# A change to a kernel

A Trainium2 kernel in Tile. Each change is traced through the code before it is run; then its result is given, and at the end why.

## The inputs

From the reference program:

~~~python
D_MODEL = 1024
BATCH = 1
SEQ = 2048
DEPTH = 2
DEC_BATCH = 8
DEC_SEQ = 4
PAST_LEN = 16384
PAGE_SIZE = 128
N_MIXERS = 2
N_CHUNK_LAYERS = (DEPTH + 1) // 2
N_SSM_LAYERS = DEPTH // 2
CHUNK = 128
EXP_A = 2 * D_MODEL
N_GROUPS_A = 8
GROUP_DIM_A = EXP_A // N_GROUPS_A
EXP_B = D_MODEL
SSM_GROUP = 16
N_GROUPS_B = EXP_B // SSM_GROUP
STATE_P = 64
DT_MIN = 1e-3
DT_MAX = 1e-1
EPS = 1e-6
kernel_name = "hybrid_chunk_gmlp_s5_decode_step"
_drawn_inputs = setup_inputs
def setup_inputs(seed: int = 0) -> dict:
    key = jax.random.key(seed)
    ks = jax.random.split(key, 28)
    f32 = jnp.float32
    nrm = lambda k, s, sc: jax.random.normal(k, s, f32) * sc
    na, nb = N_CHUNK_LAYERS, N_SSM_LAYERS
    n_idx = jnp.arange(STATE_P, dtype=f32)
    return {
        "x_prompt": nrm(ks[0], (BATCH, SEQ, D_MODEL), 1.0),
        "x_sample": nrm(ks[1], (DEC_BATCH, DEC_SEQ, D_MODEL), 1.0),
        "state_ssm_re": nrm(ks[2], (nb, DEC_BATCH, N_GROUPS_B, STATE_P), 0.3),
        "state_ssm_im": nrm(ks[3], (nb, DEC_BATCH, N_GROUPS_B, STATE_P), 0.3),
        "norm_pre": 1.0 + nrm(ks[4], (DEPTH, D_MODEL), 0.02),
        "norm_post": 1.0 + nrm(ks[5], (DEPTH, D_MODEL), 0.02),
        "w_in_a": nrm(ks[6], (na, D_MODEL, 3 * EXP_A), D_MODEL ** -0.5),
        "ln_v_g": 1.0 + nrm(ks[7], (na, EXP_A), 0.02),
        "ln_v_b": nrm(ks[8], (na, EXP_A), 0.01),
        "w_s": nrm(ks[9], (na, N_GROUPS_A, CHUNK, CHUNK), CHUNK ** -0.5),
        "b_s": 1.0 + nrm(ks[10], (na, N_GROUPS_A, CHUNK), 0.1),
        "w_out_a": nrm(ks[11], (na, EXP_A, D_MODEL), EXP_A ** -0.5),
        "w_in_b": nrm(ks[12], (nb, D_MODEL, 2 * EXP_B), D_MODEL ** -0.5),
        "a_re": -0.5 + nrm(ks[13], (nb, N_GROUPS_B, STATE_P), 0.01),
        "a_im": jnp.pi * n_idx + nrm(ks[14], (nb, N_GROUPS_B, STATE_P), 0.01),
        "log_dt": jax.random.uniform(ks[15], (nb, N_GROUPS_B), f32, math.log(DT_MIN), math.log(DT_MAX)),
        "b_re": nrm(ks[16], (nb, N_GROUPS_B, STATE_P, SSM_GROUP), (2 * SSM_GROUP) ** -0.5),
        "b_im": nrm(ks[17], (nb, N_GROUPS_B, STATE_P, SSM_GROUP), (2 * SSM_GROUP) ** -0.5),
        "c_re": nrm(ks[18], (nb, N_GROUPS_B, SSM_GROUP, STATE_P), (2 * STATE_P) ** -0.5),
        "c_im": nrm(ks[19], (nb, N_GROUPS_B, SSM_GROUP, STATE_P), (2 * STATE_P) ** -0.5),
        "d_skip": nrm(ks[20], (nb, EXP_B), 1.0),
        "w_glu1": nrm(ks[21], (nb, EXP_B, EXP_B), EXP_B ** -0.5),
        "b_glu1": nrm(ks[22], (nb, EXP_B), 0.01),
        "w_glu2": nrm(ks[23], (nb, EXP_B, EXP_B), EXP_B ** -0.5),
        "b_glu2": nrm(ks[24], (nb, EXP_B), 0.01),
        "w_out_b": nrm(ks[25], (nb, EXP_B, D_MODEL), EXP_B ** -0.5),
    }
def setup_inputs(seed=0):
    import zlib
    import numpy as np
    out = dict(_drawn_inputs(seed))
    spreads = {}
    factors = {'ln_v_g': 8.027, 'ln_v_b': 16.198, 'a_re': 14.847, 'b_glu1': 6.123, 'b_glu2': 21.65}
    for name, (base, spread) in spreads.items():
        noise = np.random.default_rng([zlib.crc32(name.encode()), seed]).standard_normal(out[name].shape)
        drawn = base * np.exp(spread * noise) if base else spread * noise
        out[name] = __import__('jax').numpy.asarray(drawn.astype(out[name].dtype))
    for name, factor in factors.items():
        out[name] = (out[name] * factor).astype(out[name].dtype)
    return out
~~~

## The kernel

This version passes the check below. Parts that the changes do not touch are left out, as marked.

~~~python
from contextlib import ExitStack, contextmanager
import numpy as np
import concourse.bass as bass
import concourse.tile as tile
from concourse import mybir
F32 = mybir.dt.float32
F32R = mybir.dt.float32r
I32 = mybir.dt.int32
AF = mybir.ActivationFunctionType
ALU = mybir.AluOpType
PSUM = bass.MemoryType.PSUM
MUL, ADD, SUB = ALU.mult, ALU.add, ALU.subtract
D = 1024
EXP = 2048
NB = 4
TB = 512
NS = 32
TX = TB + NS
AL = 512
TXP = 640
# ... lines 21 to 25 left out
J = L // 2
KO = (0, 4, 1, 5, 2, 6, 3, 7)
EPS = 1e-6
class Trunk:
    def __init__(self, tc, I, O):
        self.tc, self.nc, self.I, self.O = tc, tc.nc, I, O
        self.ctx = ExitStack()
        self.stk = None
        self.pin = False
        self.prez = []
    def pool(self, name, bufs=1, **kw):
        return self.tc.tile_pool(name=name, bufs=bufs, reuse_waits="tile", **kw)
# ... lines 38 to 42 left out
    def bank(self):
        return self.ps.tile([128, 512], F32, tag="mm", name="mm", bufs=8 - self.na)
    def aux(self):
        return self.ps.tile([128, 512], F32, tag="aux", name="aux", bufs=self.na)
    def mm(self, out, lhsT, rhs, start, stop):
        self.nc.tensor.matmul(out, lhsT, rhs, start=start, stop=stop)
    def mm3(self, out, a, b, first, last):
        self.mm(out, a[0], b[0], first, False)
        self.mm(out, a[0], b[1], False, False)
        self.mm(out, a[1], b[0], False, last)
    def split(self, hi, lo, src, e=None):
        self.nc.scalar.copy(hi, src)
        return (e or self.nc.vector).tensor_tensor(lo, src, hi.bitcast(F32), SUB)
# ... lines 56 to 63 left out
        st = self.wst.tile([128, n], F32, tag="wst", name="wst")
# ... lines 65 to 67 left out
        hi = pool.tile([128, n], F32R, tag="whi", name="whi", align_bytes=AL)
        lo = pool.tile([128, n], F32R, tag="wlo", name="wlo", align_bytes=AL)
        self.lastv = self.split(hi, lo, st)
        return hi.rearrange(pat, **kw), lo.rearrange(pat, **kw)
    def behind(self):
        return self.tc.issue_after(self.lastv.ins)
    def later(self, out, src):
        with self.tc.issue_after(self.last.ins):
            self.nc.sync.dma_start(out, src)
# ... lines 77 to 82 left out
        for _ in range(3):
# ... lines 84 to 93 left out
        for src in srcs:
# ... lines 95 to 98 left out
    def prep(self, xs, P, gbc, hn, col, stk=None):
# ... lines 100 to 102 left out
        ms = self.sm.tile([128, 4], F32, tag="ms", name="ms")[:P, :n]
        for i, x in enumerate(xs):
            for h in range(2):
                j = self.xp.tile([128, 512], mybir.dt.bfloat16, tag="junk", name="junk", bufs=1)[:P]
# ... lines 107 to 127 left out
    def evac(self, o, h, bk, st):
        self.nc.scalar.copy(o[:, h * 512:h * 512 + 512], bk)
        self.nc.vector.bn_stats(st[:, h], bk)
    def post(self, os, sts, P, gbc, res, dst, fast=False, sq=False):
        nc = self.nc
        n = len(os)
        mv = self.sm.tile([128, 4, 2], F32, tag="mv", name="mv")[:P, :n]
        ms = self.sm.tile([128, 4], F32, tag="ms", name="ms")[:P, :n]
        xs = []
        for i in range(n):
            x = self.xp.tile([128, D], F32, tag="x", name="xr")[:P]
            self.later(x, res[i])
            xs.append(x)
            if not sq:
                nc.vector.bn_aggr(mv[:, i], sts[i])
        if sq:
            nc.vector.tensor_tensor(ms, sts[:, 0], sts[:, 1], ADD)
            nc.vector.tensor_scalar(ms, ms, 1.0 / D, None, MUL)
        else:
            nc.vector.tensor_tensor(ms, mv[:, :, 0], mv[:, :, 0], MUL)
            nc.vector.tensor_tensor(ms, ms, mv[:, :, 1], ADD)
        rs = self.rstd(ms, P, n)
        for i, o in enumerate(os):
            nc.vector.scalar_tensor_tensor(o, o, rs[:, i:i + 1], gbc[:P], MUL, MUL)
            (nc.vector if fast else nc.gpsimd).tensor_tensor(xs[i], xs[i], o, ADD)
            (nc.scalar if fast == 1 else nc.gpsimd).dma_start(dst[i], xs[i])
            yield
    def consts(self):
        nc, I = self.nc, self.I
# ... lines 157 to 160 left out
        nc, I = self.nc, self.I
# ... lines 162 to 173 left out
        g = c.tile([128, D], F32, tag="gpost", name="gpost")
        self.later(g, self.I["gpost"][i:i + 1, :].to_broadcast([128, D]))
        return g
    def consts_a2(self, c, tmp):
        nc, I = self.nc, self.I
        self.gpost = self.load_gpost(c, 0)
# ... lines 180 to 184 left out
        for nm, P in (("p", 128), ("s", NS)):
# ... lines 186 to 193 left out
            bs = tmp.tile([128, 8, 128], F32, tag="x", name="bsbc")[:, :, :P]
# ... lines 195 to 197 left out
            for h0 in range(0, 8, hs):
                b = self.aux()
                self.mm(b[:, :hs * P], self.one, ws[:, h0:h0 + hs, :].rearrange("p h t -> p (h t)"), True, True)
                for h in range(h0, h0 + hs):
                    for e in range(2):
                        db = 2 * h + e
# ... lines 204 to 207 left out
    def mm_sample(self, out, st, w, first, last):
        self.mm(out, st, w[0], first, False)
        self.mm(out, st, w[1], False, last)
    def fold_sample(self, dst, b):
        nc = self.nc
        nc.scalar.copy(dst, b[32:64, :])
        nc.vector.tensor_tensor(dst, dst, b[0:32, :], ADD)
    def v_phase(self, b, hn, hook=None, uhook=None):
        nc, I = self.nc, self.I
        smp = b == NB - 1
        self.vq = []
        st = self.sm.tile([128, 4, 4, 6], F32, tag="vst", name="vst")
        if smp:
            self.vs = self.smp.tile([128, EXP], F32, name="vs")
            nc.gpsimd.memset(self.vs, 0.0)
            sts = self.smp.tile([NS, 4, 6], F32, name="vsts")
        for n in range(4):
            bk = [self.bank() for _ in range(4 + smp)]
            for kp in range(4):
# ... lines 227 to 229 left out
                for kk in range(2):
                    k = kp * 2 + kk
                    wk = (w[0][:, kk], w[1][:, kk])
# ... lines 233 to 256 left out
        mv = self.sm.tile([128, 4, 2], F32, tag="vmv", name="vmv")
# ... lines 258 to 263 left out
        self.vst = (mv, rs)
        self.norm_v(0)
    def cv_out(self, h):
        nc, I = self.nc, self.I
        c = slice(h * D, h * D + D)
        cv = self.xp.tile([128, D], F32, tag="x", name="cv")[:NS]
        for op, r in ((MUL, "lngr"), (ADD, "lnbr")):
            gb = self.xp.tile([128, D], F32, tag="x", name="gb")[:NS]
            nc.gpsimd.dma_start(gb, I[r][:, c].to_broadcast([NS, D]))
            nc.vector.tensor_tensor(cv, self.vs[:NS, c] if op == MUL else cv, gb, op)
        nc.gpsimd.dma_start(self.O["cv"][:, c], cv)
    def norm_v(self, n):
        mv, rs = self.vst
        for i in range(4):
            v = self.vq[n][:, i]
            self.nc.vector.tensor_scalar(v, v, mv[:, i, 0:1], rs[:, i:i + 1], SUB, MUL)
    def cols(self, b):
        return [(0, TB)] if b < NB - 1 else [(0, 256), (256, TX - 256)]
    def fmajor(self, w, hn, cols, ks=range(8)):
        bk = [self.bank() for _ in cols]
        for k in ks:
            for (c, n), o in zip(cols, bk):
                self.mm3(o[:, :n], (w[0][:, k], w[1][:, k]),
                         (hn[:, 0, k, c:c + n], hn[:, 1, k, c:c + n]), k == ks[0], k == ks[-1])
        return bk
    def spill(self, b, q):
        with self.tc.issue_after(self.last.ins):
            self.nc.sync.dma_start(self.gat[b // 2][4 * q:4 * q + 4].rearrange("k p x -> p k x"),
                                   self.gq[q][:, :, :TB])
    def spill_sum(self, b, k):
        t = self.gs.tile([128, 512], F32, tag="gs", name="gd", align_bytes=AL)
        g = lambda k: self.gq[k // 4][:, k % 4, :TB]
        with self.behind():
# ... lines 297 to 314 stand in the diff
        hi = pool.tile([128, 1024], F32R, tag="whi", name="whi", align_bytes=AL)
        lo = pool.tile([128, 1024], F32R, tag="wlo", name="wlo", align_bytes=AL)
        self.nc.sync.dma_start(hi.bitcast(F32), src[:, 0])
        self.last = self.nc.sync.dma_start(lo.bitcast(F32), src[:, 1])
        return [x.rearrange("p (a b) -> p a b", a=2) for x in (hi, lo)]
    def uz_phase(self, b, hn, hook=None):
        nc, I = self.nc, self.I
        smp = b == NB - 1
        cols = self.cols(b)
        self.gq = []
        for db in range(16):
            if hook:
                hook(db)
            if b % 2 == 0 and db in (6, 10, 14):
# ... lines 329 to 335 stand in the diff
            gt = self.gq[-1][:, db % 4]
            wu = self.weight(I["wuz"][db, :, 0], (8, 128))
            u = self.fmajor(wu, hn, cols)
            wz = self.weight(I["wuz"][db, :, 1], (8, 128))
            z = self.fmajor(wz, hn, cols)
            a = self.tmp.tile([128, TX], F32, tag="a", name="a")
# ... lines 342 to 344 left out
            vq = self.vq[db // 4]
            if db % 4 == 1 and db < 12:
                self.norm_v(db // 4 + 1)
            if smp and db in (2, 4):
                self.cv_out(db // 2 - 1)
            d0 = (db % 4) * 128
            s = self.bank()
            for i in range(4):
                self.mm(s[:, i * 128:i * 128 + 128], vq[:, i, d0:d0 + 128], self.wsp[:, db // 2], True, True)
            s3 = s.rearrange("p (i t) -> p i t", i=4)
            g3 = gt[:, 0:TB].rearrange("p (i t) -> p i t", i=4)
            R = self.Rp[:, db:db + 1, :].to_broadcast([128, 4, 128])
            nc.vector.scalar_tensor_tensor(g3, s3, self.lng[:, db:db + 1], R, MUL, ADD)
            n = TB
            if smp:
                s2 = self.bank()[:, :NS]
                self.mm(s2, self.vs[:, db * 128:db * 128 + 128], self.wss[:, db // 2], True, True)
                nc.vector.scalar_tensor_tensor(gt[:, TB:TX], s2, self.lng[:, db:db + 1], self.Rs[:, db], MUL, ADD)
                n = TX
            nc.vector.tensor_tensor(gt[:, :n], gt[:, :n], a[:, :n], MUL)
            if b == 0 and db > 3:
                self.cpow(db - 4)
            elif b == 1:
                n = 12 + db + db // 4
# ... lines 369 to 371 left out
            elif b == 2:
                if db == 0:
                    tb2 = self.tc.tile_pool(name="tb2", bufs=2, reuse_waits="tile")
                    p2 = tb2.__enter__()
                if db % 2 == 0:
                    self.bpow(p2, db // 2)
                if db == 15:
                    tb2.__exit__(None, None, None)
    def tmajor(self, nk, src, smp, wsrc, emit, last=False, hook=None):
        for h in range(2):
            bk = [self.bank() for _ in range(4 + smp)]
            inner = last and h == 1
            ws = []
            for kp in range(nk // 2):
                if hook:
                    hook(h * (nk // 2) + kp)
                w = self.weight(wsrc[h, kp], (2, 512))
                ws += [(w[0][:, kk], w[1][:, kk]) for kk in range(2)]
                if not inner:
                    for k in (2 * kp, 2 * kp + 1):
                        s, ss = src(k)
                        f, l = k == 0, k == nk - 1
                        for i in range(4):
                            c = slice(i * 128, i * 128 + 128)
                            self.mm3(bk[i], (s[:, 0, c], s[:, 1, c]), ws[k], f, l)
                        if smp:
                            self.mm_sample(bk[4][:64, :], ss, ws[k], f, l)
            if inner:
                if smp:
                    for k in range(nk):
                        self.mm_sample(bk[4][:64, :], src(k)[1], ws[k], k == 0, k == nk - 1)
                    emit(h, bk[4], 4)
                for i in range(4):
                    c = slice(i * 128, i * 128 + 128)
                    for k in range(nk):
                        s = src(k)[0]
                        self.mm3(bk[i], (s[:, 0, c], s[:, 1, c]), ws[k], k == 0, k == nk - 1)
                    emit(h, bk[i], i)
# ... lines 410 to 424 stand in the diff
                t, kp, c = held
                b11, b12, b22, b21 = (t[:, i] for i in range(4))
                with self.behind():
                    v.tensor_tensor(b11, b12, b11, SUB)
# ... lines 429 to 435 stand in the diff
        nc, I = self.nc, self.I
        v = nc.vector
        smp = s == 1
        oc = self.oc = self.tc.tile_pool(name="oc", bufs=2, reuse_waits="tile")
        p = oc.__enter__()
        top = [self.vg.tile([128, 2, D], F32, tag="vg", name="oq", align_bytes=AL) for _ in range(2)]
        bot = [p.tile([128, 2, D], F32, tag="oq", name="oq") for _ in range(2)]
        T, B = ([o[i // 2][:, i % 2] for i in range(4)] for o in (top, bot))
        if smp:
            os_ = self.xp.tile([128, D], F32, tag="x", name="os")[:NS]
        sts = self.sm.tile([128, 4, 4, 6], F32, tag="vst", name="ost")[:, 0].rearrange("p i x -> p (i x)")
        sts = sts[:, 0:16].rearrange("p (h i) -> p h i", h=2)
        if smp:
            st_s = self.sm.tile([128, 2, 6], F32, tag="ost4", name="ost")
        pend = []
        def squares():
            for r, h, i, x in pend:
                j = self.xp.tile([128, 512], mybir.dt.bfloat16, tag="junk", name="junk", bufs=1)
                nc.scalar.activation(j, x, AF.Square, accum_out=sts[:, h, 4 * r + i:4 * r + i + 1])
            pend.clear()
        c0, c1 = slice(0, 512), slice(512, 1024)
        gq = self.gq
        g = lambda k, c=slice(0, TB): gq[k // 4][:, k % 4, c]
        sc = slice(TB, TX)
        def even(k, src=None):
            t = p.tile([128, 512], F32, tag="ge", name="ge", bufs=4)
            self.later(t, (self.gat if src is None else src)[s][k])
            return t
        def s3(k):
            t = even(k)
            v.tensor_tensor(t, t, g(k), SUB)
            v.tensor_tensor(g(k), g(k), g(k + 8), ADD)
            return t
        def s2(k):
            t = even(k)
            v.tensor_tensor(t, g(k), t, SUB)
            return t
        def s4(k):
            t = even(k, self.gsd)
            v.tensor_tensor(t, t, g(k), SUB)
            return t
        def ssum(k):
            t = self.tmp.tile([128, TX], F32, tag="a", name="a")[:, :NS]
            v.tensor_tensor(t, g(k, sc), g(k + 8, sc), ADD)
            return t
        def fold(b):
            t = self.tmp.tile([128, TX], F32, tag="a", name="a")[:NS, :512]
            self.fold_sample(t, b)
            return t
        def out(i, pr, bk):
            st = lambda r, h, x: pend.append((r, h, i, x))
            t0, t1, b0, b1 = T[i][:, c0], T[i][:, c1], B[i][:, c0], B[i][:, c1]
            if pr == 1:
                nc.scalar.copy(t0, bk)
            elif pr == 6:
                v.tensor_tensor(t1, bk, t0, ADD)
                v.tensor_tensor(b1, bk, b1, ADD)
                v.tensor_tensor(b0, b1, b0, SUB)
                st(1, 0, b0)
            elif pr == 2:
                v.tensor_tensor(t0, bk, t0, ADD)
                st(0, 0, t0)
            elif pr == 7:
                v.tensor_tensor(b1, bk, t0, ADD)
            elif pr == 5:
                v.tensor_tensor(b1, bk, b1, ADD)
                v.tensor_tensor(t1, bk, t1, ADD)
                st(1, 1, b1)
            elif pr == 3:
                v.tensor_tensor(t1, bk, t1, ADD)
                st(0, 1, t1)
            else:
                nc.scalar.copy(b0, bk)
        def out_s(pr, b):
            if pr == 1:
                self.fold_sample(os_[:, c0], b)
            elif pr == 2:
                v.tensor_tensor(os_[:, c0], os_[:, c0], fold(b), ADD)
                v.bn_stats(st_s[:NS, 0], os_[:, c0])
            elif pr == 7:
                self.fold_sample(os_[:, c1], b)
            else:
                v.tensor_tensor(os_[:, c1], fold(b), os_[:, c1], SUB)
                v.bn_stats(st_s[:NS, 1], os_[:, c1])
        low = lambda kp: I["woa"][0, kp]
        wt = lambda i: lambda kp: self.wsd[i, kp]
        plan = ((4, lambda k: g(k + 8), lambda kp: self.wtd[3, kp], None),
# ... lines 523 to 528 left out
        def rows(r, i0, i1, os):
            b = 2 * s + r
            return self.post(os[i0:i1], sts[:, :, 4 * r + i0:4 * r + i1], 128, self.gpost,
                             [I["xp"][b, i] for i in range(i0, i1)],
                             [self.x1c(b)[i] for i in range(i0, i1)], 1 if smp else 2, True)
        def low_rows():
            for i in (0, 2):
                yield from rows(1, i, i + 2, B)
        fl = low_rows()
        for n, (pr, a, wsrc, asmp) in enumerate(plan):
            asmp = asmp if smp else None
            bk = [self.bank() for _ in range(4)]
            bs = self.bank() if asmp else None
            for kp in range(4):
# ... lines 543 to 549 left out
                wk = [(w[0][:, kk], w[1][:, kk]) for kk in range(2)]
                ks = (2 * kp, 2 * kp + 1)
                ts = []
                for k in ks:
                    x = a(k)
                    t = self.gs.tile([128, 2, TB], F32R, tag="gs", name="gs", align_bytes=AL)
# ... lines 556 to 559 left out
                        u = p.tile([128, 2 * NS], F32R, tag="gss", name="gss", align_bytes=256)
# ... lines 561 to 564 left out
                def mm(i, k):
                    c, t = slice(i * 128, i * 128 + 128), ts[k % 2]
                    self.mm3(bk[i], (t[:, 0, c], t[:, 1, c]), wk[k % 2], k == 0, k == 7)
# ... lines 568 to 577 left out
        def fin():
            if smp:
                yield from self.post([os_], [st_s[:NS]], NS, self.gpost, [I["xs"]], [self.x1s])
            if smp:
                yield from fl
            yield from rows(0, 0, 4, T)
            if not smp:
                yield from fl
        return fin()
    def prep_jobs(self, b, src, srcs, gbc, pool, tag, step=2, w=None):
        hn = pool.tile([128, 2, 8, w or (TX if b == NB - 1 else TB)], F32R, tag=tag, name="hn",
                       align_bytes=AL if pool is self.hnp else 256)
# ... lines 590 to 595 left out
        I, held = self.I, []
# ... lines 597 to 614 left out
        for i, (_, f) in enumerate(jobs):
# ... lines 616 to 620 left out
    def layer_a(self):
        I = self.I
        with ExitStack() as s:
            ca = s.enter_context(self.pool("ca"))
            self.vg = s.enter_context(self.pool("vg", 6))
            self.xp = s.enter_context(self.pool("xp", 4))
            self.gs = s.enter_context(self.pool("gs", 3))
            self.tmp = s.enter_context(self.pool("tmp", 2))
            xs0 = self.prep_load([I["xp"][0, 0]], 128)
            self.consts_a(ca, self.xp)
            hn, jobs = self.prep_jobs(0, I["xp"][0], None, self.gpre, self.hnp, "hn", 1)
            self.pre = []
            for i, (load, rest) in enumerate(jobs):
                if i < 2:
                    self.pre.append(self.weight(I["wv"][0, i], (2, 512)))
                rest(load() if i else xs0)
            self.pin = True
            fin = None
            def vhook(n):
                if b == 2:
                    for _ in range((3, 3, 2, 0)[n]):
                        with self.behind():
                            next(fin)
# ... lines 644 to 651 left out
                        self.tables_zoh()
            for b in range(NB):
                if b % 2:
                    self.unhold(hn, held)
                    if b == 3:
                        smp = self.tc.tile_pool(name="smp", bufs=1, reuse_waits="tile")
                        self.smp = smp.__enter__()
# ... lines 659 to 668 stand in the diff
                    self.oc.__exit__(None, None, None)
                if b % 2 == 0:
                    held, jobs = self.prep_held(b + 1, hn)
                    gen = self.steps(jobs)
                    self.uz_phase(b, hn, lambda db: next(gen, None) if db in (8, 10, 12, 13) else None)
                    continue
                self.uz_phase(b, hn)
                if b == 1:
                    self.tb.__exit__(None, None, None)
                    hn, jobs = self.prep_jobs(2, I["xp"][2], None, self.gpre, self.hnp, "hn", 2, TX)
                else:
                    smp.__exit__(None, None, None)
                    g1 = self.load_gpre(ca, 1)
                    hn, jobs = self.prep_jobs(0, self.x1c(0), None, g1, self.hnp, "hn")
                gen = self.steps(jobs)
                fin = self.out_pair(b // 2, lambda i: next(gen, None) if i in (0, 3, 6) else None)
            for u in range(3):
                self.prez.append(self.weight(I["wib"][8 + u], (8, 128)))
                for _ in range((0, 2, 4)[u]):
                    with self.behind():
                        next(fin)
            next(fin, None)
            self.oc.__exit__(None, None, None)
            self.hn1 = [hn]
    def zoh(self, pool, P, lay, nsq):
        nc, I = self.nc, self.I
# ... lines 695 to 697 left out
        T = [ta[:, i] for i in range(16)] + [tb[:, i] for i in range(16)]
        ar, ai, dt, x, k, r, p, e, s, c, z, den, ki, od, sg, t = T[:16]
        ms = T[16]
# ... lines 701 to 764 left out
        sq = [(Ar, Ai)]
# ... lines 766 to 779 left out
    def tables_zoh(self):
        nc, I = self.nc, self.I
        v = nc.vector
        self.tb = self.tc.tile_pool(name="tb", bufs=1, reuse_waits="tile")
# ... lines 784 to 789 left out
        sq, (Fr, Fi), p = self.zoh(self.xp, 128, "s", 7)
        for t, lo in ((U, 1.0), (W, 0.0)):
            v.memset(t[0:64, 0], lo)
            v.memset(t[64:128, 0], 1.0 - lo)
        for n, (ar, ai) in zip((1, 2, 4, 8), sq):
            m = min(n, J + 1 - n)
            sc = self.xp.tile([128, 16, 64], F32, tag="x", name="tsc")[:, :m]
# ... lines 797 to 821 left out
    def tables_e(self):
        nc, v, e = self.nc, self.nc.vector, self.nc.gpsimd
        sq, (Fr, Fi), p = self.zoh(self.xp, 64, "g", 2)
        E = [self.xp.tile([128, 16, 64], F32, tag="x", name="tE")[:64, :J] for _ in range(2)]
# ... lines 826 to 828 left out
        for n, (ar, ai) in zip((1, 2, 4), sq):
            sc = sct[:, :n]
# ... lines 831 to 837 left out
        nc, I = self.nc, self.I
# ... lines 839 to 847 left out
            bs = tp.tile([128, 8, 16], F32, tag="bs", name="bs", bufs=2)
# ... lines 849 to 862 left out
        fb, gl = c // 4, g0 % 8
# ... lines 864 to 888 left out
        nc, I = self.nc, self.I
# ... lines 890 to 901 left out
        t = self.gs.tile([128, 512], F32, tag="gs", name="bt", align_bytes=AL)
# ... lines 903 to 937 left out
                        S = self.hnp.tile([128, 32, 2, CW + 1], F32, tag="hn", name="S",
                                          align_bytes=AL).rearrange("p g r c -> p r g c")
# ... lines 940 to 970 left out
    def relay(self, dst, o, c0, n):
        i0, ni = c0 // 128, n // 128
# ... lines 973 to 975 left out
    def xb_step(self, xf, fb, blocks):
        nc, I = self.nc, self.I
        b0, nb = blocks[0], len(blocks)
# ... lines 979 to 994 left out
        nc, I = self.nc, self.I
        for fb in fbs:
# ... lines 997 to 1012 left out
    def state_in(self, sp, S, u):
# ... lines 1014 to 1016 left out
        for gh in range(2):
# ... lines 1018 to 1020 left out
            B = sp.tile([128, 4, 128], F32, tag="B", name="Bi")
# ... lines 1022 to 1050 left out
    def scan(self, S, t):
        v = self.nc.vector
        t1, t2 = t[:, 0], t[:, 1]
        D = self.dc[3]
# ... lines 1055 to 1059 left out
    def s5_out(self, fp, opa, opb, S):
        nc, I = self.nc, self.I
# ... lines 1062 to 1064 left out
        for u in range(16):
# ... lines 1066 to 1068 left out
            T = opa.tile([128, 4, 128], F32, tag="T", name="T", bufs=3)
# ... lines 1070 to 1103 left out
            yield
    def finals(self, fp, opb, S):
        nc, I = self.nc, self.I
# ... lines 1107 to 1110 left out
        t = opb.tile([128, 2, 2, 4, 64], F32, tag="adv", name="ht", bufs=1)[:, 0, 0].rearrange("p g c -> p (g c)")
# ... lines 1112 to 1124 left out
        nc.gpsimd.dma_start(self.O["sp"], o)
        b = self.aux()
        f = hs.rearrange("p r g b -> p (r g b)")
        for i in range(4):
            nc.tensor.transpose(b[:, i * 128:i * 128 + 128], f[:, i * 128:i * 128 + 128], self.ident)
        o = fp.tile([128, 512], F32, tag="f", name="hso")
        v.tensor_copy(o, b)
        nc.gpsimd.dma_start(self.O["ss"].rearrange("i p n -> p i n"), o.rearrange("p (i n) -> p i n", i=4))
    def layer_c(self):
# ... lines 1134 to 1157 stand in the diff
        t = pool.tile([128, TX if q else TB], F32, tag="y", name="yst", bufs=2 if q else 1)
        nc.sync.dma_start(t[:, :TB].rearrange("p (j c) -> p j c", j=4),
                          self.yd[k].rearrange("j k g c -> (k g) j c")[:, 4 * q:4 * q + 4, :])
        if q == 3:
# ... lines 1162 to 1181 stand in the diff
            w2 = self.weight(I["wg2"][fb], (8, 128))
# ... lines 1183 to 1188 stand in the diff
            if smp:
                nc.sync.dma_start(zt[:, TB:], self.zsd[fb])
            a = self.gt.tile([128, TX], F32, tag="a", name="ga")
            for (c, nn), x1, x2 in zip(cols, p1, p2):
                nc.scalar.activation(a[:, c:c + nn], x2[:, :nn], AF.Sigmoid, bias=self.bg[1][:, fb:fb + 1])
                nc.vector.scalar_tensor_tensor(a[:, c:c + nn], x1[:, :nn], self.bg[0][:, fb:fb + 1], a[:, c:c + nn],
                                               ADD, MUL)
# ... lines 1196 to 1253 stand in the diff
            e.scalar_tensor_tensor(x[:, c], og[:, c], rs, x[:, c], MUL, ADD)
            (nc.scalar, nc.sync)[h].dma_start(dst[:, c], x[:, c])
    def build(self):
        tc = self.tc
        with self.ctx as s:
            dr = s.enter_context(tc.tile_pool(name="dr", bufs=1, space=bass.MemoryType.DRAM))
            self.dr = dr
            self.x1d = dr.tile([16, 128, D], F32, name="x1d")
            self.x1s = dr.tile([NS, D], F32, name="x1s")
            self.cst = s.enter_context(self.pool("cst"))
            self.sm = s.enter_context(self.pool("sm", 2))
            self.wst = s.enter_context(self.pool("wst", 2))
            self.d4, self.d8, *self.dc = (self.cst.tile([128, 2, 2, 32], F32, name=f"d{n}")
                                          for n in (4, 8, 16, 32, 64, 128))
# ... lines 1268 to 1273 stand in the diff
            self.ed = [t(f"ed{i}", [J, 64, 64]) for i in range(2)]
            self.cod = [t(f"cod{i}", [128, 8, J, 16]) for i in range(8)]
            self.td = [t(f"td{i}", [128, 8, 128]) for i in range(8)]
            self.bind = [t(f"bind{i}", [128, 8, 128]) for i in range(8)]
            self.xd = [t(f"xd{i}", [16, 16, 8, CW]) for i in range(8)]
            self.zd = [t(f"zd{i}", [128, NB, 16, 32]) for i in range(8)]
            self.gd = [t(f"gd{i}", [128, 2, 4, NC_]) for i in range(8)]
            self.zsd = [t(f"zsd{i}", [128, NS]) for i in range(8)]
            self.yd = [t(f"yd{i}", [16, 16, 8, NC_]) for i in range(8)]
            self.ysd = [t(f"ysd{i}", [4, 16, 8, 8]) for i in range(8)]
            self.whs, self.wn = [s.enter_context(self.pool("whl", 3))] * 3, 0
# ... lines 1285 to 1292 left out
def _layout(inp):
# ... lines 1294 to 1296 left out
    perm = np.arange(128).reshape(8, 16).T.reshape(-1)
    out["xp"] = c(a["x_prompt"].reshape(16, 128, D)[:, perm]).reshape(4, 4, 128, D)
    out["xs"] = c(a["x_sample"].transpose(1, 0, 2).reshape(NS, D))
    out["gpre"], out["gpost"] = a["norm_pre"], a["norm_post"]
# ... lines 1301 to 1304 left out
    def tm(w, nk):
        return c(w.reshape(nk // 2, 2, 128, 2, 512).transpose(3, 0, 2, 1, 4)).reshape(2, nk // 2, 128, 1024)
# ... lines 1307 to 1321 left out
    ws, bs = a["w_s"][0], a["b_s"][0]
# ... lines 1323 to 1346 left out
def kernel(**inputs):
# ... lines 1348 to 1350 left out
    arrays, I, O = {}, {}, {}
    for n, v in _layout(inputs).items():
        arrays[f"in_{n}_dram"] = v
        I[n] = nc.dram_tensor(f"in_{n}_dram", v.shape, mybir.dt.from_np(v.dtype), kind="ExternalInput").ap()
    for n, shape in _OUTS.items():
        O[n] = nc.dram_tensor(f"out_{n}_dram", shape, F32, kind="ExternalOutput").ap()
    with tile.TileContext(nc, schedule_with_timeline_sim=True) as tc:
        Trunk(tc, I, O).build()
    res = _run(nc, [arrays], core_ids=[0]).results[0]
# ... lines 1360 to 1366 left out
~~~

## The check

Each version is built for the chip and then run in the instruction-level simulator with its race detector on. The run must end, and the outputs must be finite and agree with the reference within bounds. A version can fail by a data race, a semaphore race, a deadlock, NaN or inf, wrong values, a read of memory that it has not written, or a refusal by the build. The simulator fills memory that was never written with NaN and refuses most reads of bytes that still belong to an earlier tile. Tile gives a tile its slot at its first write; tiles of one tag take their slots in the order in which the code first writes them, while other ready work may be reordered; a deadlock over slots is found when the kernel is built. The race detector takes semaphore waits and drains, with what follows from them, as order. Queue order serves between TensorE's matmuls and transposes, except in the row-tile case below; on another engine it does not order a compute instruction's write after an earlier compute instruction's read, whatever the distance. It also counts as data races, when nothing orders them, two engines on one PSUM bank and 32-partition quadrant, reads included; two matmuls from different row tiles of one tiling mode into one bank and quadrant; and two Pool instructions in which different Q7 cores both read or both write the same 16 partitions, the cores being counted from each operand's start partition. A wait on an engine's compute instruction covers its earlier compute instructions. Most reads of SBUF or PSUM bytes last written under another tensor's name are refused, padding included.

## Change 1, to the kernel above

~~~diff
--- before.py
+++ after.py
@@ -297,18 +297,20 @@
             self.nc.vector.tensor_tensor(t, g(k), g(k + 8), ADD)
         self.nc.gpsimd.dma_start(self.gsd[b // 2][k], t)
     def presplit(self, u):
+        if u > len(self.ahead):
+            return
         if u:
-            i, kp, hi, lo = self.held_w
+            out, hi, lo = self.held_w
             with self.tc.issue_after(self.last.ins):
-                self.nc.sync.dma_start(self.wsd[i, kp, :, 0], hi.bitcast(F32))
-                self.nc.sync.dma_start(self.wsd[i, kp, :, 1], lo.bitcast(F32))
+                self.nc.sync.dma_start(out[:, 0], hi.bitcast(F32))
+                self.nc.sync.dma_start(out[:, 1], lo.bitcast(F32))
             self.held_w = hi = lo = None
-        if u < 12:
-            i, kp = (1, 2, 0)[u // 4], u % 4
+        if u < len(self.ahead):
+            src, out = self.ahead[u]
             t, hi, lo = (self.gs.tile([128, 1024], d, tag="gs", name="ws", align_bytes=AL) for d in (F32, F32R, F32R))
-            self.later(t, self.wtd[i, kp])
+            self.later(t, src)
             self.split(hi, lo, t)
-            self.held_w = i, kp, hi, lo
+            self.held_w = out, hi, lo
     def weight_ready(self, src):
         pool = self.whs[self.wn % len(self.whs)]
         self.wn += 1
@@ -329,7 +331,7 @@
                 self.spill(b, (db - 6) // 4)
             if b % 2 == 0 and db > 8:
                 self.spill_sum(b, db - 9)
-            if b == 1 and db < 13:
+            if b % 2:
                 self.presplit(db)
             if db % 4 == 0:
                 self.gq.append(self.vg.tile([128, 4, TX], F32, tag="vg", name="gq", align_bytes=AL))
@@ -410,15 +412,15 @@
             else:
                 for i in range(4 + smp):
                     emit(h, bk[i], i)
-    def combine_w(self):
-        v, w = self.nc.vector, self.I["woa"]
+    def combine_w(self, w, nk, dst):
+        v = self.nc.vector
         held = None
-        for s in range(9):
+        for s in range(2 * nk + 1):
             nxt = None
-            if s < 8:
+            if s < 2 * nk:
                 kp, c = s // 2, slice((s % 2) * 512, (s % 2) * 512 + 512)
                 t = self.vg.tile([128, 4, 512], F32, tag="vg", name="tw", align_bytes=AL)
-                for i, (h, k) in enumerate(((0, kp), (1, kp), (1, kp + 4), (0, kp + 4))):
+                for i, (h, k) in enumerate(((0, kp), (1, kp), (1, kp + nk), (0, kp + nk))):
                     self.later(t[:, i], w[h, k][:, c])
                 nxt = t, kp, c
             if held:
@@ -429,7 +431,7 @@
                     v.tensor_tensor(b12, b22, b12, SUB)
                     v.tensor_tensor(b22, b22, b11, SUB)
                     v.tensor_tensor(b21, b22, b21, SUB)
-                self.nc.gpsimd.dma_start(self.wtd[:, kp].rearrange("i p x -> p i x")[:, :, c], t)
+                self.nc.gpsimd.dma_start(dst[:, kp].rearrange("i p x -> p i x")[:, :, c], t)
             held = nxt
             yield
     def out_pair(self, s, hook):
@@ -659,10 +661,17 @@
                         self.stk = self.smp.tile([128, 8, 2 * NS], F32R, name="stk", align_bytes=AL)
                         for e in range(2):
                             self.nc.gpsimd.tensor_copy(self.stk[:, :, e * NS:e * NS + NS], hn[:, e, :, TB:TX])
-                cw = self.combine_w() if b == 1 else None
-                self.v_phase(b, hn, vhook, (lambda i: i % 2 == 0 and next(cw)) if cw else None)
-                if cw:
+                if b % 2:
+                    nk, iv = (4, 2) if b == 1 else (2, 4)
+                    cw = self.combine_w(I["woa" if b == 1 else "wob"], nk, self.wtd if b == 1 else self.wtb)
+                    if b == 1:
+                        self.ahead = [(self.wtd[i, kp], self.wsd[i, kp]) for i in (1, 2, 0) for kp in range(4)]
+                    else:
+                        self.ahead = [(self.plan_b(i, kp), self.wsb[i, kp]) for i in range(7) for kp in range(2)]
+                    self.v_phase(b, hn, vhook, lambda i: i % iv == 0 and next(cw))
                     next(cw)
+                else:
+                    self.v_phase(b, hn, vhook)
                 if b == 1:
                     self.tables_e()
                 if b == 2:
@@ -1134,24 +1143,40 @@
         nc, I = self.nc, self.I
         with ExitStack() as s:
             cc = self.cc = s.enter_context(self.pool("cc"))
+            self.yb = s.enter_context(self.pool("yb"))
             self.mp = s.enter_context(self.pool("mp"))
             self.gt = s.enter_context(self.pool("gt", 2))
             self.xp = s.enter_context(self.pool("xp3", 4))
-            self.op2 = s.enter_context(self.pool("op2", 6))
-            self.whs = self.whs + [s.enter_context(self.pool("whl2", 1))] * 1
+            self.gs = s.enter_context(self.pool("gs2", 4))
             self.bg = []
             for nm in ("bg1", "bg2"):
                 t = cc.tile([128, 8], F32, name=nm)
                 nc.sync.dma_start(t, I[nm])
                 self.bg.append(t)
-            y = self.y0
-            for q in range(4):
-                m, stk = self.glu(q, y)
-                if q < 3:
-                    y = self.load_y(q + 1)
-                self.out_b(q, m, stk)
+            y1 = self.y_tile(1)
+            m0 = self.glu(0, self.y0, lambda fb: self.y_part(self.yp, y1, 1, KO[fb]))
+            y2 = self.y_tile(2)
+            m1 = self.glu(1, y1, lambda fb: self.y_part(self.yp, y2, 2, KO[fb]))
+            fin = self.out_b(0, m0, m1)
+            y3 = []
+            def hook(fb):
+                if fb < 4:
+                    for _ in range(2):
+                        with self.behind():
+                            next(fin)
+                    return
+                if fb == 4:
+                    next(fin, None)
+                    y3.append(self.y_tile(3))
+                for k in KO[2 * fb - 8:2 * fb - 6]:
+                    self.y_part(self.yp, y3[0], 3, k)
+            m2 = self.glu(2, y2, hook)
+            m3 = self.glu(3, y3[0], lambda fb: None)
+            for _ in self.out_b(1, m2, m3):
+                pass
     def y_tile(self, q):
-        return self.yq.tile([128, 2, 8, TX if q == 3 else TB], F32R, tag="hb3", name="y", align_bytes=256)
+        pool, tag = (self.yb, "yb") if q % 2 else (self.yq, "hb3")
+        return pool.tile([128, 2, 8, TX if q == 3 else TB], F32R, tag=tag, name="y", align_bytes=256)
     def y_part(self, pool, y, q, k):
         nc = self.nc
         n = TX if q == 3 else TB
@@ -1162,20 +1187,14 @@
             nc.sync.dma_start(t[:, TB:].rearrange("p (j c) -> p j c", j=4),
                               self.ysd[k].rearrange("j k g c -> (k g) j c"))
         self.split(y[:, 0, k, :n], y[:, 1, k, :n], t[:, :n])
-    def load_y(self, q):
-        y = self.y_tile(q)
-        for k in KO:
-            self.y_part(self.yp, y, q, k)
-        return y
-    def glu(self, q, y):
+    def glu(self, q, y, hook):
         nc, I = self.nc, self.I
         smp = q == 3
         cols = [(0, TB)] if q < 3 else [(0, 256), (256, TX - 256)]
         n = TX if smp else TB
-        m = self.mp.tile([128, 2, 8, TXP], F32R, tag="m", name="m", align_bytes=AL)
+        m = self.mp.tile([128, 8, TX], F32, tag="m", name="m", bufs=2)
         if q == 0:
             self.gpost = None
-        stk = self.mp.tile([128, 8, 2 * NS], F32R, name="stk2", align_bytes=AL) if smp else None
         for fb in range(8):
             w1 = self.weight(I["wg1"][fb], (8, 128))
             p1 = self.fmajor(w1, y, cols, KO)
@@ -1183,6 +1202,7 @@
             if self.gpost is None:
                 self.gpost = self.load_gpost(self.cc, 1)
             p2 = self.fmajor(w2, y, cols, KO)
+            hook(fb)
             zt = self.gt.tile([128, TX], F32, tag="z", name="zt")
             nc.sync.dma_start(zt[:, :TB].rearrange("p (b x) -> p b x", b=NB),
                               self.zd[fb][:, :, 4 * q:4 * q + 4, :].rearrange("p b j c -> p b (j c)"))
@@ -1196,58 +1216,175 @@
             sz = self.gt.tile([128, TX], F32, tag="s", name="gs")
             nc.scalar.activation(sz[:, :n], zt[:, :n], AF.Sigmoid)
             nc.gpsimd.tensor_tensor(sz[:, :n], zt[:, :n], sz[:, :n], MUL)
-            nc.vector.tensor_tensor(a[:, :TB].rearrange("p (j b c) -> p j b c", j=4, b=4),
+            nc.vector.tensor_tensor(m[:, fb, :TB].rearrange("p (j b c) -> p j b c", j=4, b=4),
                                     a[:, :TB].rearrange("p (j b c) -> p j b c", j=4, b=4),
                                     sz[:, :TB].rearrange("p (b j c) -> p j b c", j=4, b=4), MUL)
             if smp:
-                nc.vector.tensor_tensor(a[:, TB:], a[:, TB:], sz[:, TB:], MUL)
-            self.split(m[:, 0, fb, :n], m[:, 1, fb, :n], a[:, :n])
-            if smp:
-                for e in range(2):
-                    nc.gpsimd.tensor_copy(stk[:, fb, e * NS:(e + 1) * NS], m[:, e, fb, TB:TX])
-        return m, stk
-    def out_b(self, q, m, stk):
-        nc, I = self.nc, self.I
-        smp = q == 3
-        o = [self.op2.tile([128, D], F32, tag="o", name="o") for _ in range(4)]
+                nc.vector.tensor_tensor(m[:, fb, TB:], a[:, TB:], sz[:, TB:], MUL)
+        return m
+    def plan_b(self, i, kp):
+        w, t = self.I["wob"], self.wtb
+        return (t[3, kp], w[0, kp], t[1, kp], t[2, kp], t[0, kp], w[1, kp + 2], w[0, kp + 2])[i]
+    def out_b(self, s, me, mo):
+        nc = self.nc
+        v = nc.vector
+        smp = s == 1
+        o = self.yb.tile([128, 8, D], F32, tag="yb", name="o", align_bytes=256)
+        T, B = ([o[:, 4 * r + i] for i in range(4)] for r in range(2))
+        c0, c1, sc = slice(0, 512), slice(512, 1024), slice(TB, TX)
+        yo = self.O["yp"].rearrange("(c j) d -> j c d", j=16)
+        sts = self.sm.tile([128, 4, 4, 6], F32, tag="vst", name="ost")[:, 0].rearrange("p i x -> p (i x)")
+        sts = sts[:, 0:16].rearrange("p (h i) -> p h i", h=2)
         if smp:
-            os_ = self.op2.tile([128, D], F32, tag="o", name="os")[:NS]
-        sts = [self.sm.tile([128, 2, 6], F32, tag=f"ost{i}", name="ost") for i in range(4 + smp)]
-        yo = self.O["yp"].rearrange("(c j) d -> j c d", j=16)
-        def src(k):
-            return m[:, :, k], (stk[:, k] if smp else None)
-        def emit(h, bk, i):
-            c = slice(h * 512, h * 512 + 512)
-            if i == 4:
-                self.fold_sample(os_[:, c], bk)
-                nc.vector.bn_stats(sts[4][:NS, h], os_[:, c])
-                nc.gpsimd.tensor_tensor(os_[:, c], os_[:, c], self.gpost[:NS, c], MUL)
-            elif smp:
-                nc.vector.bn_stats(sts[i][:, h], bk)
-                nc.vector.tensor_tensor(o[i][:, c], bk, self.gpost[:, c], MUL)
+            os_ = self.yq.tile([128, D], F32, tag="hb3", name="os", align_bytes=256)[:NS]
+            st_s = self.sm.tile([128, 2, 6], F32, tag="ost4", name="ost")
+        pend = []
+        def squares():
+            for r, h, i, x in pend:
+                j = self.mp.tile([128, 512], mybir.dt.bfloat16, tag="junk", name="junk", bufs=1)
+                nc.scalar.activation(j, x, AF.Square, accum_out=sts[:, h, 4 * r + i:4 * r + i + 1])
+                if smp and r == 0:
+                    v.tensor_tensor(x, x, self.gpost[:, h * 512:h * 512 + 512], MUL)
+            pend.clear()
+        E, O = (lambda k, c=slice(0, TB), m=m: m[:, k, c] for m in (me, mo))
+        def tmp():
+            return self.mp.tile([128, 512], F32, tag="ge", name="ge", bufs=2)
+        def s3(k):
+            t = tmp()
+            v.tensor_tensor(t, E(k), O(k), SUB)
+            v.tensor_tensor(O(k), O(k), O(k + 4), ADD)
+            return t
+        def s2(k):
+            v.tensor_tensor(E(k), O(k), E(k), SUB)
+            return E(k)
+        def s4(k):
+            t = tmp()
+            v.tensor_tensor(t, E(k + 4), E(k), SUB)
+            return t
+        def ssum(k):
+            t = self.gt.tile([128, TX], F32, tag="s", name="ssum")[:, :NS]
+            v.tensor_tensor(t, O(k, sc), O(k + 4, sc), ADD)
+            return t
+        def fold(b):
+            t = self.gt.tile([128, TX], F32, tag="s", name="fold")[:NS, :512]
+            self.fold_sample(t, b)
+            return t
+        def out(i, pr, bk):
+            st = lambda r, h, x: pend.append((r, h, i, x))
+            t0, t1, b0, b1 = T[i][:, c0], T[i][:, c1], B[i][:, c0], B[i][:, c1]
+            if pr == 1:
+                nc.scalar.copy(t0, bk)
+            elif pr == 6:
+                v.tensor_tensor(t1, bk, t0, ADD)
+                v.tensor_tensor(b1, bk, b1, ADD)
+                v.tensor_tensor(b0, b1, b0, SUB)
+                st(1, 0, b0)
+            elif pr == 2:
+                v.tensor_tensor(t0, bk, t0, ADD)
+                st(0, 0, t0)
+                if smp:
+                    squares()
+                    self.post1(T[i], sts[:, :, i], 128, self.x1d[8 * s + i], yo[8 * s + i], v, True)
+            elif pr == 7:
+                v.tensor_tensor(b1, bk, t0, ADD)
+            elif pr == 5:
+                v.tensor_tensor(b1, bk, b1, ADD)
+                v.tensor_tensor(t1, bk, t1, ADD)
+                st(1, 1, b1)
+            elif pr == 3:
+                v.tensor_tensor(t1, bk, t1, ADD)
+                st(0, 1, t1)
             else:
-                self.evac(o[i], h, bk, sts[i])
-            if smp and h:
-                if i == 4:
-                    self.post1(os_, sts[4][:NS], NS, self.x1s, self.O["ys"], nc.vector)
-                else:
-                    self.post1(o[i], sts[i], 128, self.x1d[4 * q + i], yo[4 * q + i],
-                               nc.vector)
-        self.tmajor(8, src, smp, I["wob"], emit, smp)
-        if not smp:
-            j = 4 * q
-            for _ in self.post(o, sts, 128, self.gpost, [self.x1d[j + i] for i in range(4)],
-                               [yo[j + i] for i in range(4)]):
-                pass
-    def post1(self, og, st, P, res, dst, e):
+                nc.scalar.copy(b0, bk)
+        def out_s(pr, b):
+            if pr == 1:
+                self.fold_sample(os_[:, c0], b)
+            elif pr == 2:
+                v.tensor_tensor(os_[:, c0], os_[:, c0], fold(b), ADD)
+                v.bn_stats(st_s[:NS, 0], os_[:, c0])
+                v.tensor_tensor(os_, os_, self.gpost[:NS], MUL)
+                self.post1(os_, st_s[:NS], NS, self.x1s, self.O["ys"], v)
+            elif pr == 7:
+                self.fold_sample(os_[:, c1], b)
+            else:
+                v.tensor_tensor(os_[:, c1], fold(b), os_[:, c1], SUB)
+                v.bn_stats(st_s[:NS, 1], os_[:, c1])
+        def rows(r, i0, i1):
+            j = 8 * s + 4 * r
+            return self.post((T, B)[r][i0:i1], sts[:, :, 4 * r + i0:4 * r + i1], 128, self.gpost,
+                             [self.x1d[j + i] for i in range(i0, i1)], [yo[j + i] for i in range(i0, i1)],
+                             False if smp else 2, True)
+        def low_rows():
+            for i in (0, 2):
+                yield from rows(1, i, i + 2)
+        fl = low_rows()
+        plan = ((4, lambda k: O(k + 4), None),
+                (1, E, lambda k: O(k, sc)),
+                (7, s3, lambda k: O(k, sc)),
+                (6, s2, None),
+                (5, O, None),
+                (3, s4, ssum),
+                (2, lambda k: E(k + 4), lambda k: O(k + 4, sc)))
+        for n, (pr, a, asmp) in enumerate(plan):
+            asmp = asmp if smp else None
+            bk = [self.bank() for _ in range(4)]
+            bs = self.bank() if asmp else None
+            inner = smp and pr == 2
+            ts, wk = [], []
+            for kp in range(2):
+                if kp == 1:
+                    squares()
+                for _ in range(((0, 1), (2, 1))[n - 5][kp] if smp and n > 4 else 0):
+                    with self.behind():
+                        next(fl)
+                w = self.weight_ready(self.wsb[n, kp])
+                for kk in range(2):
+                    k = 2 * kp + kk
+                    wk.append((w[0][:, kk], w[1][:, kk]))
+                    t = self.gs.tile([128, 2, TB], F32R, tag="gs", name="gs", align_bytes=AL)
+                    self.lastv = self.split(t[:, 0], t[:, 1], a(k))
+                    ts.append(t)
+                    if asmp:
+                        y = asmp(k)
+                        u = self.mp.tile([128, 2 * NS], F32R, tag="gss", name="gss", bufs=2, align_bytes=256)
+                        self.split(u[:, :NS], u[:, NS:], y)
+                        self.mm_sample(bs[:64, :], u, wk[k], k == 0, k == 3)
+                if asmp and kp:
+                    out_s(pr, bs)
+                def mm(i, k):
+                    c, t = slice(i * 128, i * 128 + 128), ts[k]
+                    self.mm3(bk[i], (t[:, 0, c], t[:, 1, c]), wk[k], k == 0, k == 3)
+                ks = (2 * kp, 2 * kp + 1)
+                if kp == 0 and not inner:
+                    for k in ks:
+                        for i in range(4):
+                            mm(i, k)
+                elif kp:
+                    for i in range(4):
+                        for k in (range(4) if inner else ks):
+                            mm(i, k)
+                        out(i, pr, bk[i])
+        squares()
+        def fin():
+            if not smp:
+                yield from rows(0, 0, 4)
+                yield from fl
+            else:
+                yield from fl
+        return fin()
+    def post1(self, og, st, P, res, dst, e, sq=False):
         nc = self.nc
         v = nc.vector
         mv = self.sm.tile([128, 4, 2], F32, tag="mv", name="mv")[:P, 0]
         ms = self.sm.tile([128, 4], F32, tag="ms", name="ms")[:P, :1]
         x = self.xp.tile([128, D], F32, tag="x", name="xr")[:P]
         self.later(x, res)
-        v.bn_aggr(mv, st)
-        v.scalar_tensor_tensor(ms, mv[:, 0:1], mv[:, 0:1], mv[:, 1:2], MUL, ADD)
+        if sq:
+            v.tensor_tensor(ms, st[:, 0:1], st[:, 1:2], ADD)
+            v.tensor_scalar(ms, ms, 1.0 / D, None, MUL)
+        else:
+            v.bn_aggr(mv, st)
+            v.scalar_tensor_tensor(ms, mv[:, 0:1], mv[:, 0:1], mv[:, 1:2], MUL, ADD)
         rs = self.rstd(ms, P, 1)
         for h in range(2):
             c = slice(h * 512, h * 512 + 512)
@@ -1268,6 +1405,8 @@
             t = lambda n, shape: dr.tile(shape, F32, name=n)
             self.gat = [t(f"gat{i}", [16, 128, TB]) for i in range(2)]
             self.wtd = t("wtd", [4, 4, 128, 1024])
+            self.wtb = t("wtb", [4, 2, 128, 1024])
+            self.wsb = t("wsb", [7, 2, 128, 2, 1024])
             self.wsd = t("wsd", [3, 4, 128, 2, 1024])
             self.gsd = [t(f"gsd{i}", [8, 128, TB]) for i in range(2)]
             self.bsd = t("bsd", [128, 64, 16])
~~~

### Trace

1. Hunks in order.
- `presplit` takes its jobs from `self.ahead`: tag `gs`, three 4 KiB tiles per job.
- `uz_phase` calls it for both odd blocks.
- `combine_w` is given weights, `nk` and a destination: tag `vg`, DRAM `wtb`.
- `layer_a` runs it at b=3 too, with `iv` 4.
- `layer_c` drops `op2` and `whl2`, adds `yb` (1 slot) and `gs2` (4), and pipelines y loads and stores by hooks.
- `glu` returns an fp32 `m` [128,8,544], 2 slots.
- `out_b` becomes a seven-product scheme over two quarters: `ge`, `gss`, `junk`, banks in fours plus one for the sample.
- `post1` gains `sq`. DRAM `wtb`, `wsb` are added.

2. Do the generator trips match? `combine_w` yields `2*nk+1` times. For b=1 that is 9, against hook trips i=0,2,..,14 (8) plus `next(cw)`. For b=3 it is 5, against i=0,4,8,12 plus one. This takes 16 hook calls per phase, which the old code's 9 steps at `i % 2 == 0` also imply; the call line is left out. At b=3 w indices reach `kp + nk` = 3, in a `wob` laid out over four pairs. All of `wtb[:, 0:2]` is stored by the last step.

3. Can `vg` starve at b=3? Six slots: live `tw` tiles peak at two (`held`, `nxt`) and `vq` at four, 6 in all. At i=12 tw3 is loaded, tw2 is combined and stored. The final `next(cw)` releases tw3 before `uz_phase` asks for `gq`. The release of b=2's own `gq` tiles lies in left-out lines.

4. Is every `wsb` entry written? `ahead` has 7*2 = 14 jobs. u=0 loads job 0; u=13 stores 12 and loads 13; u=14 is not above 14, stores 13; u=15 returns. For b=1, 12 jobs, u=12 stores the last, u=13..15 return, as before. At each u the held hi, lo are stored before three new `gs` tiles are first written, so three slots suffice. Loads from `wtb` read the same DRAM tile that `combine_w` stores, so Tile orders them.

5. Algebra. The visible and passing `combine_w` gives index 0 = T1 = B12-B11, 1 = T3 = B22-B12, 2 = T2 = B22-T1, 3 = T4 = T2-B21. `plan_b` gives T4, B11, T3, T2, T1, B22, B21. The operands are O(k+4)=A22, E=A11, s3=A11-A21, s2=S1-A11, O=S1, s4=A12-S2, E(k+4)=A12. Each pairs with the right product. Outputs: b0=P4, t0=P1, b1=P7+P1, then t1=P6+P1, b1=P1+P6+P7, b0=b1-P4; b1+P5=C22; t1+P5+P3=C12; t0+P2=C11. All four blocks hold.

6. Do in-place updates spoil a later operand? `s3` overwrites O(0..3) with S1 after P1 and P4 are split; P6 and P5 want S1. `s2` overwrites E(0..3) with S2, which `s4` wants. O(4..7), E(4..7) are untouched. The sample columns `sc` are outside `slice(0, TB)`, so P7's sample still reads A.

7. Sample: c0 = s1·B11 + s2·B21. c1 = (s1+s2)·B22 - s1·(B22-B12) = s2·B22 + s1·B12. Correct. The samples come from `mo` = m3, the one quarter where `glu` writes `m[:, fb, TB:]`. `os_` has both halves before the `gpost` product, and `st_s` both entries before `bn_aggr`.

8. Statistics order. `pend` of product n is flushed at kp=1 of n+1. At n=5, kp=1 `squares()` flushes P5's row-1 sums, and only afterwards comes the first `next(fl)`. Counts for n=5,6: 0+1+2+1 = 4, equal to the four yields of the low rows. For smp T halves: t1 is squared and scaled at n=6 kp=1; t0 in `out` for pr 2, right before `post1`. B is not scaled in `squares` and gets `gbc` in `post`. No row is scaled twice.

9. `yb` with one slot: y1, o(0), y3, o(1). o(0) is first written after `glu(1)`'s matmuls read y1. y3 must follow the end of `fin`: s=0 yields 4+4 = 8, and fb 0..3 take two each, 8; at fb=4 `next(fin, None)` ends it, and only then is y3's first part written. KO slices at fb 4..7 are 0:2, 2:4, 4:6, 6:8, all eight parts. o(1) follows `glu(3)`. On `hb3`: y0, y2, os; y2's parts are written in `glu(1)` after y0's last read in `glu(0)`. No cycle.

10. Other slots. `m`: m2 needs m0 or m1 freed, whose last reads are P2's and P5's splits in `out_b(0)`. `gs2`: four per product, `ts` holds exactly four. `whl`: three, two live per product; the inner P2 keeps both. `xp3`: four for `rows(0, 0, 4)`, released row by row through stores. In s=1 the second low-row group has finished before `post1` takes `ms` and rs, so two `sm` slots are not held across. `vst` has two slots for the two `sts`.

11. PSUM. Four banks plus one out of `8 - na`; the old `tmajor` also used `4 + smp`. Kp=0 starts a group in each bank, kp=1 continues it, and each bank holds one group. In inner mode `bs` is written first, then each `bk[i]` runs k=0..3 whole. Each `mm3` sets start on its first matmul at k==0 only. Per the Trainium skill's PSUM page `first_mm` clears a whole bank in the written quadrants; with one group per bank nothing else is lost. Vector ops take one PSUM operand each (`bk` or `b[0:32]`), which that page requires.

12. Never-written reads? `o`: b0, t0, b1, t1 are each written by P4, P1, P7, P6 before being read. `sts`: 16 entries, h 0/1 by 8 rows, all accumulated. `m` for q<3 is read to TB only. `gss` u is written in full, 32+32 columns, before `mm_sample`. `mv` in the `sq` branch is neither written nor read.

13. Space. Removed outside `sm`: m 40960, stk2 2048, op2 24576, whl2 8192 = 75776 bytes. Added: yb 34816, m 2*17408 = 34816, junk 1024, ge 4096, gss 512, gs2 16384 = 91648. Growth outside `sm` is 15872 bytes per partition. Adding wst 8192, whl 24576, xp3 16384, gt 13056, hb3 34816 and gpost 4096 makes 192768, under about 212992 (208 KiB). About 20 KB remains for `cst`, `sm`, `yp` and pools opened in left-out lines, so the total cannot be formed; the printed figures do not overflow.

14. Engine neighbours: new Pool work in `out_b` is only `post`'s adds and DMAs on SBUF tiles, with starts at partition 0, one tile's accesses under Tile's tracking. In-place `v.tensor_tensor(x, x, gpost)` after the ScalarE Square is a tracked write after read. The slots that y loads on `nc.sync` wait on are freed by earlier code.

15. Weighing. No printed line yields a fault. The riskiest new access is y3's write into the `yb` slot of o(0); eight yields spent by fb=3 and `next(fin, None)` at fb=4 close it. The residual risk is SBUF room in layer C with pool sizes unseen. Forecast: the version should pass.

Verdict before the run: it passes the check (chance of passing: 77 in 100).

### Result

The version passed the check. It also gave the right result on a Trainium2 chip.

## Why change 1 passed

A near version read memory that it had not written, or went out of bounds:

~~~text
RuntimeError: Attempt to read data for sbuf tensor ost_21521 (id: 2514) accessed memory that's potentially conflicting with
  - ost_11794 (line 448, 
~~~

From that version to this one:

~~~diff
--- before.py
+++ after.py
@@ -1335,5 +1335,5 @@
                 if kp == 1:
                     squares()
-                if smp and n > 4:
+                for _ in range(((0, 1), (2, 1))[n - 5][kp] if smp and n > 4 else 0):
                     with self.behind():
                         next(fl)
~~~

The easiest break is in the second `out_b` call, where the low rows are finished inside the product loop. The first `next(fl)` makes `post` read both halves of `sts` for rows 4 and 5 through `tensor_tensor(ms, sts[:, 0], sts[:, 1], ADD)`. The half `h` = 1 of those rows comes from product 5, plan index 4: `st(1, 1, b1)` only appends to `pend`. The ScalarE accumulation is issued by `squares()` at index 5, `kp == 1`.

The near version called `next(fl)` on both trips of indices 5 and 6. Its first call, at index 5, `kp` 0, came before that flush. In trace order no write to those `sts` entries existed yet, so Tile had nothing to wait for. The message refuses a read of `ost` bytes that still belong to an earlier `ost`; the pair is likely this `sts` view and the one from `out_pair`, in the same `vst` tag.

The passing line, `((0, 1), (2, 1))[n - 5][kp]`, makes no call at that point. Its first call follows `squares()` in the same trip, and 0+1+2+1 still gives the four yields. The deciding rule is in the code's order together with the simulator's refusal in the message: a read must be traced after the write that fills its bytes.

The trace in hindsight. The forecast was right. Step 8 decided it: it placed the flush of P5's row-1 sums at index 5, `kp` 1, "only afterwards comes the first `next(fl)`", and counted 0+1+2+1 = 4. Step 12 added that all 16 `sts` entries are accumulated. Step 2's count of hook calls, step 3's release of b=2's tiles and step 13's remaining pools rest on left-out lines; the accepted build and clean simulator run settle the room and the slots for this version. The chip result was also right.

To carry over. When statistics are queued in a list and flushed later, and a generator that reads them is moved inside the loop, place its first `next` against the flush of the last product that feeds those rows, not only against the total number of yields.
